# A change to a kernel

A Trainium2 kernel in Tile for eight cores. Each change is traced through the code before it is run; then its result is given, and at the end why.

## The inputs

From the reference program:

~~~python
D_MODEL = 1024
BATCH = 1
SEQ = 512
DEPTH = 1
CTX_LEN = 256
GRID_W = 64
NORM_EPS = 1e-6
A_GROUPS = 8
A_WIDTH = 1024
A_GW = A_WIDTH // A_GROUPS
A_CHUNK = 128
B_HEADS = 8
B_HEAD_DIM = 128
B_WIDTH = B_HEADS * B_HEAD_DIM
B_CHUNK = 64
SHORT_CONV = 3
D_FF = 2816
FFN_CONV = 3
OFF_K = 0
OFF_V = OFF_K + B_WIDTH
OFF_BA = OFF_V + B_WIDTH
OFF_Q = OFF_BA + 4 * B_HEADS
OFF_Z = OFF_Q + B_WIDTH
OFF_U = OFF_Z + B_WIDTH
OFF_AV = OFF_U + A_WIDTH
OFF_GA = OFF_AV + A_WIDTH
OFF_GB = OFF_GA + D_MODEL
IN_COLS = OFF_GB + D_MODEL
STATE_COLS = OFF_Q
kernel_name = 'hybrid_gmlp_gdn_dit_block'
_first_inputs = setup_float32
_narrow_inputs = setup_float32
~~~

The reference program's inputs, by name, type and shape, before any split over the cores:

~~~text
x: bfloat16 [1, 512, 1024]
c: bfloat16 [1, 1024]
ctx: bfloat16 [1, 256, 1024]
c_ctx: bfloat16 [1024]
w_mod: bfloat16 [1, 1024, 6144]
b_mod: bfloat16 [1, 6144]
norm1_g: bfloat16 [1, 1024]
w_in: bfloat16 [1, 1024, 8224]
conv_qkv: bfloat16 [1, 3, 3072]
a_log: bfloat16 [1, 2, 8]
dt_bias: bfloat16 [1, 2, 8]
onorm_g: bfloat16 [1, 128]
w_proj_b: bfloat16 [1, 1024, 1024]
a_ln_g: bfloat16 [1, 1024]
a_ln_b: bfloat16 [1, 1024]
a_ws: bfloat16 [1, 8, 128, 128]
a_bs: bfloat16 [1, 8, 128]
w_proj_a: bfloat16 [1, 1024, 1024]
w_out: bfloat16 [1, 1024, 1024]
norm2_g: bfloat16 [1, 1024]
w_up: bfloat16 [1, 1024, 5632]
ffn_conv_w: bfloat16 [1, 3, 2816]
ffn_conv_b: bfloat16 [1, 2816]
w_down: bfloat16 [1, 2816, 1024]
final_g: bfloat16 [1024]
~~~

## The kernel

This version passes the check below. Parts that the changes do not touch are left out, as marked.

~~~python
import numpy as np
import ml_dtypes
from concourse import mybir
import concourse.bass as bass
BF = mybir.dt.bfloat16
F32 = mybir.dt.float32
I32 = mybir.dt.int32
I16 = mybir.dt.int16
ALU = mybir.AluOpType
AF = mybir.ActivationFunctionType
G8 = [list(range(8))]
EPS = 1e-6
D = 1024
NB = 1056 + 1024
OFF_K, OFF_V, OFF_BA, OFF_Q = 0, 1024, 2048, 2080
OFF_Z, OFF_U, OFF_AV, OFF_GA = 3104, 4128, 5152, 6176
A8 = ("core_a", "core_b", "hbm")
LEVELS = [1, 2, 4, 8, 16, 32, 64]
def input_shard_spec():
    return {
        "x": (None, A8, None),
        "ctx": (None, A8, None),
# ... lines 23 to 38 left out
    def add(name, m):
        nonlocal pos
        cols[name] = (pos, pos + m.shape[1])
        pos += m.shape[1]
        mats.append(m.astype(np.float32))
# ... lines 44 to 58 left out
def kernel(tc, ins, outs):
    nc = tc.nc
    V, S, T, P = nc.vector, nc.scalar, nc.tensor, nc.gpsimd
# ... lines 62 to 66 left out
    ps = es.enter_context(tc.psum_pool(name="ps", bufs=1))
    es1 = ExitStack()
    eb = es1.enter_context(tc.sbuf_pool(name="eb", bufs=1))
    def bank(name, shape, dt=F32, tag="b"):
        return ps.tile(shape, dt, name=name, tag=tag, bufs={"b": 5, "f": 2, "a": 1}[tag])
    cur = [eb]
    def tile(name, shape, dt=BF, pool=None, tag=None):
        return (pool or cur[0]).tile(shape, dt, name=name, **({"tag": tag, "bufs": 1} if tag else {}))
# ... lines 75 to 77 left out
    def C(name):
        a, b = ccol[name]
        return cst[:, a:b]
# ... lines 81 to 88 left out
    def rows(eng, t, r0, ap, n=128):
        k = ap.shape[-1] // n
        eng.dma_start(out=t[r0 : r0 + k, 0:n], in_=ap.rearrange("o (k p) -> (o k) p", p=n))
# ... lines 92 to 104 left out
    P.dma_start(out=alog[:], in_=ins["a_log"].rearrange("o d h -> o (d h)").broadcast_to([128, 2]))
    P.dma_start(out=dtb[:], in_=ins["dt_bias"].rearrange("o d h -> o (d h)").broadcast_to([128, 2]))
    cvp = tile("cvp", [3, 3, 128])
    P.dma_start(out=cvp[:], in_=ins["conv_qkv"][0].rearrange("t (w c) -> t w c", w=3)[:, :, bass.ds(pid * 128, 128)])
    nc.scalar.dma_start(out=cst[:, 256:], in_=ctab[:, 256:])
    def wslice(name, off, n=128):
        t = tile(name, [128, 8, n], tag=name)
        d = nc.sync.dma_start(out=t[:], in_=w_in[:, bass.ds(pid * n + off, n)].rearrange("(k p) f -> p k f", p=128))
        return t, d
    wk, _ = wslice("wk", OFF_K)
# ... lines 115 to 130 left out
    def ld(eng, out_, in_):
        later.append(eng.dma_start(out=out_, in_=in_))
# ... lines 133 to 151 left out
    def big(name, src, k, n, pool=None):
        t = tile(name, [128, k, n], pool=pool)
        for h in range(0, k, 2):
            later.append(nc.sync.dma_start(out=t[:, h : h + 2, :], in_=src[h * 128 : (h + 2) * 128, :].rearrange("(k p) f -> p k f", p=128)))
        return t
# ... lines 157 to 169 left out
    def open_cc(stack, tiles):
        ccx[0] = stack.enter_context(tc.collective(replica_groups=G8, shared_outs=[t[:] for t in tiles], sems=len(tiles)))
        ccx[1] = iter(ccx[0].sems)
    es2 = ExitStack()
    open_cc(es2, allout)
    def gather(dst, src, pat="R p f -> S p R f", rearr=False):
        cc = ccx[0]
        sem = next(ccx[1])
        inc = cc.remote_dma_broadcast_einops(dst, src, remote_sem=sem, **{"rearrange" if rearr else "repeat": pat})
        cc.wait_inc(sem, inc, acquire=[dst])
    def order(i_, j_, cls=mybir.DependencyClass.NoSync):
        tc.add_manual_dep(i_.ins, j_.ins.name, mybir.DependencyInfo(cls, mybir.DependencyReason.DATA), reason="order")
        return i_
    def nosync(i_, j_):
        return order(i_, j_)
    def sync(i_, j_):
        return order(i_, j_, mybir.DependencyClass.Sync)
    def warm(n, after):
        p = bank("warm", [128, 512], F32, "f")
        for _ in range(n):
            after = nosync(T.matmul(p[:], C("id"), cst[:, 0:512], start=True, stop=True), after)
        return after
    def rsqrt(x, shape, name):
        y = tile(name + "_y", shape, F32)
        t = tile(name + "_t", shape, F32)
        V.tensor_scalar(t[:].bitcast(I32), x.bitcast(I32), 1, None, ALU.logical_shift_right)
        V.tensor_scalar(y[:].bitcast(I32), t[:].bitcast(I32), -1, 0x5F3759DF, ALU.mult, ALU.add)
        for _ in range(2):
            V.scalar_tensor_tensor(t[:], x, -0.5, y[:], ALU.mult, ALU.mult)
            V.tensor_tensor(t[:], t[:], y[:], ALU.mult)
            V.scalar_tensor_tensor(y[:], t[:], 1.5, y[:], ALU.add, ALU.mult)
        return y
# ... lines 202 to 206 left out
    def power(x, shape, name, e, op0=None, s0=0.0):
        y = tile(name, shape, F32)
        if op0 is not None:
            P.tensor_scalar(y[:], x, s0, None, op0)
            x = y[:]
        return y, P.tensor_tensor(y[:], x, pws[e][0 : shape[0], 0:1].broadcast_to(shape), ALU.pow)
    sqj = tile("sqj", [96, D], tag="sqj")
    ssa = tile("ssa", [96, 2], F32)
    sq_i = S.activation(sqj[:, 0:512], xin[:, 0:512], AF.Square, accum_out=ssa[:, 0:1])
    V.tensor_tensor_reduce(sqj[:, 512:1024], xin[:, 512:1024], xin[:, 512:1024], 1.0, D * EPS, ALU.mult, ALU.add, ssa[:, 1:2])
    Yt = [[tile(f"Y{d}{l}", [128, 6, 128], pool=sb, tag=f"Y{d}{l}") for l in range(6)] for d in range(2)]
    yz = [(l, d) for l in range(6) for d in range(2)]
    zero = lambda l, d: P.memset(Yt[d][l][:].rearrange("p a b -> p (a b)").bitcast(I32), 0)
    for l, d in yz[:4]:
        zero_i = zero(l, d)
    prp = bank("prp", [128, 16], BF)
    T.transpose(prp[:], prm[:, :], cst[0:16, 0:16])
    pT = tile("pT", [128, 16], F32)
    V.tensor_copy(pT[:], prp[:])
    th = tile("cth", [128, 16], F32)
    nosync(S.activation(th[:], pT[:, 0:16], AF.Tanh, scale=0.5), sq_i)
    V.scalar_tensor_tensor(th[:], th[:], 1.0, pT[:, 0:16], ALU.add, ALU.mult)
    cT = tile("cT", [128, 8, 2], pool=sb)
# ... lines 230 to 235 left out
    xn_i = V.tensor_scalar(xn[:, 0:512], xin[:, 0:512], rsx[:], None, ALU.mult)
    xn2_i = S.activation(xn[:, 512:1024], xin[:, 512:1024], AF.Copy, scale=rsx[:])
    m1p = bank("m1p", [128, 2, 2])
    for j in range(2):
        for k in range(8):
            m1_i = T.matmul(m1p[:, j, :], wm1[:, k, j * 128 : (j + 1) * 128], cT[:, k, :], start=k == 0, stop=k == 7)
    pnp = bank("pnp", [128, 10], BF)
    nosync(T.transpose(pnp[:], prn[:, :], cst[0:10, 0:10]), m1_i)
    pN = tile("pN", [128, 10], F32)
    nosync(V.tensor_copy(pN[:], pnp[:]), xn_i)
    n1T, b1T = pN[:, 0:8], pN[:, 8:10]
    m1s = tile("m1s", [128, 2, 2], F32)
    V.tensor_tensor(m1s[:], m1p[:], b1T.unsqueeze(2).broadcast_to([128, 2, 2]), ALU.add)
    fl = lambda t: t[:].rearrange("p a b -> p (a b)")
    fl3 = lambda t: t[:].rearrange("p r a b -> p r (a b)")
    gather(m1g[:], fl(m1s))
    cxp = bank("cxp", [128, 8, 32], BF)
    for k in range(8):
        T.transpose(cxp[:, k, :], xn[64:96, k * 128 : (k + 1) * 128], cst[64:96, 64:96])
    xtp = [bank(f"xtp{i}", [128, 4, 64], BF) for i in range(2)]
    for k in range(8):
        last_t = T.transpose(xtp[k % 2][:, k // 2, :], xn[0:64, k * 128 : (k + 1) * 128], cst[0:64, 0:64])
    warm_i = warm(8, last_t)
    m1v = m1g[:].rearrange("p r (j v) -> p (r j) v", v=2)
    A1 = tile("A1", [128, 8, 2], F32)
    V.scalar_tensor_tensor(A1[:], m1v[:, 8:16, :], 1.0, n1T.unsqueeze(2).broadcast_to([128, 8, 2]), ALU.add, ALU.mult)
    xts = tile("xts", [128, 8, 64])
    cts = tile("cts", [128, 8, 32])
    ctf = tile("ctf", [128, 8, 32], F32)
    bc = lambda ap, n: ap.broadcast_to([128, 8, n])
    V.tensor_tensor(ctf[:], cxp[:], bc(A1[:, :, 1:2], 32), ALU.mult)
    V.tensor_tensor(cts[:], ctf[:], bc(m1v[:, 0:8, 1:2], 32), ALU.add)
    gather(fl3(cg), fl(cts))
    gate = None
    for k in range(8):
        if k % 2:
            ins_ = V.tensor_scalar(xts[:, k, :], xtp[k % 2][:, k // 2, :], A1[:, k, 0:1], m1v[:, k, 0:1], ALU.mult, ALU.add)
        else:
            ins_ = S.activation(xts[:, k, :], xtp[k % 2][:, k // 2, :], AF.Identity, scale=A1[:, k, 0:1], bias=m1v[:, k, 0:1])
        pgate = ins_
    gather(fl3(xg), fl(xts))
    def pg(i_):
        tc.add_manual_dep(i_.ins, pgate.ins.name, mybir.DependencyInfo(mybir.DependencyClass.Sync, mybir.DependencyReason.DATA), reason="keep the queue free")
        return i_
    def tok_mm(outf, h, nt, w, after=None):
        for t in range(nt):
            for k in range(8):
                i_ = T.matmul(outf(t), h[:, k, 128 * t : 128 * t + 128], w[:, k, :], start=k == 0, stop=k == 7)
                if after is not None:
                    order(i_, after)
        return i_
    pe = [None]
    def pe_order(i_):
        if pe[0] is not None:
            order(i_, pe[0])
        pe[0] = i_
        return i_
    def mm(o, l, r, start, stop):
        return pe_order(T.matmul(o, l, r, start=start, stop=stop))
    def tr(o, i_):
        return pe_order(T.transpose(o, i_, C("id")))
    fills = []
    def fill(n):
        for _ in range(min(n, len(fills))):
            fills.pop(0)()
    hx = tile("hx", [128, 8, 512])
    hc = tile("hc", [128, 8, 256])
    for k in range(8):
        hc_i = P.tensor_copy(hc[:, k, :].rearrange("p (r f) -> p r f", r=8), cg[:, :, k, :])
        hg_i = hc_i if k == 0 else hg_i
    for d in later:
        sync(d, hg_i)
    wbs = tile("wbs", [128, 8, 4])
    wbs_i = pg(P.tensor_copy(wbs[:].unsqueeze(3), wba[:].rearrange("p k (c h) -> p k c h", h=8)[:, :, :, bass.ds(pid, 1)]))
    nosync(wbs_i, hc_i)
    for l, d in yz[4:]:
        nosync(zero(l, d), wbs_i)
    for k in range(8):
        hx_i = V.tensor_copy(hx[:, k, :].rearrange("p (r f) -> p r f", r=8), xg[:, :, k, :])
    cvtp = bank("cvtp", [128, 3, 4], BF, "f")
    cvT = tile("cvT", [128, 3, 3], F32)
    dg = tile("dg", [128, 9, 128])
    def proj_c(w, h, n, tag):
        st = {}
        def go(k):
            if k == 0:
                st["p"] = bank("pj", [128, n], F32, tag)
            mm(st["p"][:].rearrange("p (r f) -> p r f", r=8), w[:, k, :], h[:, :, k, :], k == 0, k == 7)
            if k == 7:
                st["r"] = eb.tile([128, n], BF, name="cvr", tag=f"cvr{n}", bufs=2)
                st["i"] = S.activation(st["r"][:], st["p"][:], AF.Copy)
        return st, [lambda k=k: go(k) for k in range(8)]
    def conv_c(st, wi, n, dst, tag, after=None):
        s2 = {}
        def go(k):
# ... lines 331 to 338 left out
            else:
                mm(y[:, 0 : n - 1], dg[:, 3 * wi + 2, :], r[:, 1:n], False, True)
                u = eb.tile([128, n], BF, name="cvu", tag=f"cvu{n}", bufs=2)
                t_ = s2["t"] = S.activation(u[:], y[:], AF.Tanh, scale=0.5)
                if after is not None:
                    nosync(t_, after[0])
                s2["v"] = V.scalar_tensor_tensor(dst, u[:], 1.0, y[:], ALU.add, ALU.mult)
        return s2, [lambda k=k: go(k) for k in range(3)]
    def run(ts):
        for t_ in ts:
            t_()
    def toks(src, n, nm, tag, evac):
        st = {}
        def go(t):
            if t == 0:
                st["tp"] = bank("tp" + nm, [128, n, 128], BF, tag)
            tr(st["tp"][:, t, :], src[:, t * 128 : (t + 1) * 128])
            if t == n - 1:
                evac(st["tp"])
        return [lambda t=t: go(t) for t in range(n)]
    def proj_tm(w, tag, st):
        def go(t, k):
            if t == 0 and k == 0:
                st["p"] = bank("pt", [128, 4, 128], F32, tag)
            st["i"] = mm(st["p"][:, t, :], hx[:, k, 128 * t : 128 * t + 128], w[:, k, :], k == 0, k == 7)
        return [lambda t=t, k=k: go(t, k) for t in range(4) for k in range(8)]
    def proj_cm(w, j0, tag, done):
        st = {}
        def go(b, k):
            if b == 0 and k == 0:
                st["p"] = bank("pu", [128, 512], F32, tag)
            mm(st["p"][:, 256 * b : 256 * b + 256].rearrange("p (r f) -> p r f", r=4), w[:, k, j0 : j0 + 128], xg[:, 4 * b : 4 * b + 4, k, :], k == 0, k == 7)
            if b == 1 and k == 7:
                done(st["p"])
        return [lambda b=b, k=k: go(b, k) for b in range(2) for k in range(8)]
# ... lines 374 to 383 left out
    for i in range(9):
        i_ = V.tensor_scalar(dg[:, i, :], C("id"), cvT[:, i // 3, i % 3 : i % 3 + 1], None, ALU.mult)
        if i > 2:
            order(i_, hx_i)
    run(conv_c(st_kc, 0, 256, kT[:, 0:256], "b")[1])
    xrp = bank("xrp", [128, 8, 64], BF, "b")
    xrp_0 = None
    for k in range(8):
# ... lines 392 to 397 left out
    for t in range(6):
        for k in range(8):
            src = hc[:, k, 128 * t : 128 * t + 128] if t < 2 else hx[:, k, 128 * t - 256 : 128 * t - 128]
            mm(bap[:, t, :], src, wbs[:, k, :], k == 0, k == 7)
    za = tile("za", [128, 6, 2], F32)
    V.tensor_tensor(za[:], bap[:, :, 2:4], dtb[:].unsqueeze(1).broadcast_to([128, 6, 2]), ALU.add)
    zab = tile("zab", [128, 6, 2], F32)
    zab_i = V.scalar_tensor_tensor(zab[:], za[:], -1.0, za[:], ALU.mult, ALU.min)
    tb = tile("tb", [128, 6, 2], F32)
    tb_i = S.activation(tb[:], bap[:, :, 0:2], AF.Tanh, scale=0.5)
    ze_i = S.activation(zab[:], zab[:], AF.Exp)
    kcv, t_ = conv_c(st_kx, 0, 512, kT[:, 256:768], "b")
# ... lines 410 to 414 left out
    zln = tile("zln", [128, 6, 2], F32)
    ln_i = nosync(S.activation(zln[:], zab[:], AF.Ln, bias=1.0), kcv["t"])
    nosync(ln_i, tb_i)
    lexp_i = nosync(S.activation(one1[:], one1[:], AF.Exp), ln_i)
# ... lines 419 to 426 left out
    for t in range(6):
        mm(ssp[:, t : t + 1], sq[:, t, :], C("ones")[:, 0:1], True, True)
    kss = tile("rkss", [128, 6], F32)
    V.tensor_scalar(kss[:], ssp[:], 4 * EPS, None, ALU.add)
    rk2 = tile("rk2", [128, 6], F32)
    V.reciprocal(rk2[:], kss[:])
    njs = tile("njs", [128, 2, 6], F32)
    V.tensor_tensor(njs[:], beta[:], rk2[:].unsqueeze(1).broadcast_to([128, 2, 6]), ALU.mult)
    kk = []
    for t0, n in ((0, 4), (4, 2)):
        b_ = bank("kk", [128, n, 128])
        for t in range(n):
            c = slice((t0 + t) * 128, (t0 + t + 1) * 128)
            mm(b_[:, t, :], kT[:, c], kT[:, c], True, True)
        kk.append(b_)
    kkj = tile("kkj", [128, 2, 6, 128], tag="kkj")
    kj = lambda d, a, n: njs[:, d, a : a + n].unsqueeze(2).broadcast_to([128, n, 128])
    ka_i = V.tensor_tensor(kkj[:, 0, 0:4, :], kk[0][:], kj(0, 0, 4), ALU.mult)
    kb_i = V.tensor_tensor(kkj[:, 0, 4:6, :], kk[1][:], kj(0, 4, 2), ALU.mult)
    V.scalar_tensor_tensor(zln[:], za[:], 0.0, zln[:], ALU.max, ALU.add)
    g = tile("g", [128, 2, 6], F32)
    g_i = V.scalar_tensor_tensor(
        g[:].rearrange("p d t -> p t d"), zln[:], -1.0, eal[:].unsqueeze(1).broadcast_to([128, 6, 2]), ALU.mult, ALU.mult
    )
    for i_ in (ka_i, kb_i):
# ... lines 452 to 456 left out
    E = tile("E", [128, 2, 6, 128])
    gf = g[:].rearrange("p d t -> p (d t)")
    for d in range(2):
        for t in range(6):
            i_ = (P if d == 1 and t > 2 else V).tensor_scalar(gt[:, d, t, :], C("tb" if d else "tf"), g[:, d, t : t + 1], None, ALU.mult)
            if d == 0:
                gtd_i = i_
            if not (d == 1 and t > 2):
                gtv_i = i_
            else:
                gtp_i = i_
    gh = tile("gh", [128, 12])
# ... lines 469 to 473 left out
    irk, _ = power(qk4[:], [128, 6], "irk", 0.5)
    for d in range(2):
        e0 = bank("e0", [128, 2, 128])
        st = C("sb" if d else "sf")
        mm(e0[:], st, gt[:, d, 0:2, :], True, True)
        S.activation(E[:, d, 0:2, :], e0[:], AF.Exp)
        e1 = bank("e1", [128, 4, 128])
        mm(e1[:], C("id"), C("nb" if d else "nf").unsqueeze(1).broadcast_to([128, 4, 128]), True, False)
        mm(e1[:], st, gt[:, d, 2:6, :], False, True)
        e_i = S.activation(E[:, d, 2:6, :], e1[:], AF.Exp)
        if d == 0:
            run(t_av[16:24])
    for t in (4, 5):
        nosync(S.activation(kkj[:, 1, t, :], kk[1][:, t - 4, :], AF.Copy, scale=njs[:, 1, t : t + 1]), e_i)
    for i_ in (ka_i, kb_i):
        nosync(i_, gtv_i)
    order(V.tensor_tensor(kkj[:, 1, 0:4, :], kk[0][:], kj(1, 0, 4), ALU.mult), gtv_i)
    cup = bank("cup", [128, 36])
    for o, m_, a, n in ((0, "tf", 0, 6), (6, "tb", 6, 6), (12, "sf", 0, 6), (18, "sb", 6, 6), (24, "ones", 0, 12)):
        mm(cup[:, o : o + n], C(m_), gh[:, a : a + n], True, False)
        mm(cup[:, o : o + n], C(m_), gl[:, a : a + n], False, True)
# ... lines 495 to 497 left out
    MT = tile("MT", [128, 2, 6, 128])
# ... lines 499 to 501 left out
    nex_i = P.tensor_scalar(nex[:], ex[:, 0], -1.0, None, ALU.mult)
    js = tile("js", [128, 2, 6], F32)
    P.tensor_scalar(js[:], njs[:], -1.0, None, ALU.mult)
    jx = tile("jx", [128, 2, 6], F32)
    P.tensor_tensor(jx[:], js[:], ex[:, 1], ALU.mult)
    run(t_av[24:32])
    va = tile("va", [128, 4, 128])
    lst = tile("lst", [128, 2, 4], F32)
    for t in range(4):
        g_i = S.activation(va[:, t, :], av["p"][:, t, :], AF.Gelu_apprx_tanh, accum_out=lst[:, 0, t : t + 1])
        nosync(g_i, ex_i)
    gelu_i = [g_i]
    Ti = [tile(f"Ti{d}", [128, 6, 128]) for d in range(2)]
    Ri = [tile(f"Ri{d}", [128, 6, 128]) for d in range(2)]
    idb = C("id").unsqueeze(1).broadcast_to([128, 6, 128])
    for d in range(2):
        nosync(P.tensor_copy(Ti[d][:], idb), hc_i)
        nosync(P.tensor_copy(Ri[d][:], idb), hc_i)
    def half(ap, hi, s):
        v = ap.rearrange("p m (b h s) -> p m b h s", h=2, s=s)
        return v[:, :, :, 1 if hi else 0, :]
    def wide(ap, s):
        return ap.rearrange("p (b s) -> p b s", s=s).unsqueeze(1).broadcast_to([128, 6, 64 // s, s])
    chains = {}
    def chained(key, i_):
        if key in chains:
            order(i_, chains[key])
        chains[key] = i_
        return i_
    def first_level(d):
        tcol = half(Ti[d][:], d == 1, 1)
        yp = bank("yp", [128, 6, 64, 1])
        for m in range(6):
            mm(yp[:, m], MT[:, d, m, :], tcol[:, m], True, True)
        chained("v", V.copy_predicated(tcol, wide(C(f"{'mb' if d else 'mf'}1").bitcast(I16), 1), yp[:]))
    def first_r(d):
        rcol, msk = half(Ri[d][:], d == 0, 1), C(f"{'mf' if d else 'mb'}1")
        if d:
            return chained("v", V.copy_predicated(rcol, wide(msk.bitcast(I16), 1), half(MT[:, d], d == 0, 1)))
        r1 = tile(f"r1{d}", [128, 6, 64, 1])
        P.tensor_tensor(r1[:], half(MT[:, d], d == 0, 1), wide(msk, 1), ALU.mult)
        return P.tensor_tensor(rcol, rcol, r1[:], ALU.add)
    Ys = {}
    def step_y(d, s):
        Y = Yt[d][LEVELS.index(s) - 1]
        tcol = half(Ti[d][:], d == 1, s)
        yp = bank("yp", [128, 6, 64 // s, s])
        for m in range(6):
            mm(yp[:, m], MT[:, d, m, :], tcol[:, m], True, True)
        chained("v", V.tensor_tensor(half(Y[:], d == 1, s), yp[:], wide(C(f"{'mb' if d else 'mf'}{s}"), s), ALU.mult))
        Ys[d] = Y
    pend = {}
    def pre_z(d, s):
        if s < 64:
            tcol = half(Ti[d][:], d == 1, s)
            zp = pend["z", d] = bank("zp", [128, 6, 64 // s, s])
            if d:
                mm(zp[:], C("id"), tcol, True, False)
    def step_z(d, s):
        if s == 64:
            return
        tcol, yc = half(Ti[d][:], d == 1, s), half(Ys[d][:], d == 1, s)
        zp = pend["z", d]
        for m in range(6):
            mm(zp[:, m], Ri[d][:, m, :], yc[:, m], d == 0, d == 0 or m == 5)
        if d:
            chained("s", S.copy(tcol, zp[:]))
        else:
            chained("v", V.tensor_tensor(tcol, tcol, zp[:], ALU.add))
    def step_w(d, s):
        rcol = half(Ri[d][:], d == 0, s)
        wp = bank("wp", [128, 6, 64 // s, s])
        if d:
            mm(wp[:], C("id"), rcol, True, False)
        for m in range(6):
            mm(wp[:, m], Ys[d][:, m, :], rcol[:, m], d == 0, d == 0 or m == 5)
        if d:
            chained("s", S.copy(rcol, wp[:]))
        else:
            chained("v", V.tensor_tensor(rcol, rcol, wp[:], ALU.add))
    ktok = tile("ktok", [128, 6, 128])
# ... lines 583 to 587 left out
    QK = tile("QK", [128, 2, 4, 128], tag="xn")
    QKj = tile("QKj", [128, 2, 4, 128])
    qss = tile("rqss", [128, 4], F32)
    rq2 = tile("rq2", [128, 4], F32)
    col = lambda ap, n: ap.unsqueeze(2).broadcast_to([128, n, 128])
    def ev_k(tp):
        S.copy(ktok[:], tp[:])
        for d in range(2):
            nosync(P.tensor_tensor(nkg[:, d], ktok[:], col(nex[:, d], 6), ALU.mult), r0_i)
        for d in range(2):
            P.tensor_tensor(kd[:, d], ktok[:], col(jx[:, d], 6), ALU.mult)
    def ev_v(tp):
        for t in range(6):
            S.activation(vs[:, t, :], tp[:, t, :], AF.Copy, scale=irk[:, t : t + 1])
    def ev_q(tp):
        S.copy(qtok[:], tp[:])
        for d in range(2):
            P.tensor_tensor(qg[:, d], qtok[:], col(ex[:, 0, d, 2:6], 4), ALU.mult)
    qn = {}
    def q_norm(t):
        if t == 0:
            sq = tile("rqsq", [128, 4, 128])
            V.tensor_tensor(sq[:].rearrange("p t f -> p (t f)"), qT[:], qT[:], ALU.mult)
            qn["sq"], qn["p"] = sq, bank("rqssp", [128, 4], F32, "f")
        mm(qn["p"][:, t : t + 1], qn["sq"][:, t, :], C("ones")[:, 0:1], True, True)
        if t == 3:
            V.tensor_scalar(qss[:], qn["p"][:], 4 * EPS, None, ALU.add)
            V.tensor_scalar(rq2[:], qss[:], 16384.0 * EPS, None, ALU.mult)
    def qk_mm(t):
        if t == 0:
            qn["k"] = bank("qk", [128, 4, 128], F32, "f")
        mm(qn["k"][:, t, :], kT[:, (t + 2) * 128 : (t + 3) * 128], qT[:, t * 128 : (t + 1) * 128], True, True)
    def qk_done(d, h):
        for t in (2 * h, 2 * h + 1):
            S.activation(QKj[:, d, t, :], qn["k"][:, t, :], AF.Copy, scale=js[:, d, t + 2 : t + 3])
        if h:
            P.tensor_tensor(QK[:, d], QKj[:, d], E[:, d, 2:6, :], ALU.mult)
    st_q, t_q = proj_c(wq, xg, 512, "f")
    lt = {}
    awT = tile("awT", [128, 128])
    pB = tile("pB", [128, 34], F32, pool=sb)
    sc = tile("sc", [128, 128])
    def mix_a():
        p = bank("awp", [128, 128], BF, "f")
        tr(p[:], aw[:])
        S.copy(awT[:], p[:])
    def mix_b():
        p = bank("scp", [128, 128], F32, "f")
        mm(p[:], lnb[:], awT[:], True, False)
        mm(p[:], C("ones")[0:1, :], absr[:], False, True)
        S.copy(sc[:], p[:])
    def late_a():
        p = bank("prbp", [128, 34], BF, "f")
        pe_order(T.transpose(p[:, 0:21], prb[:], cst[0:21, 0:21]))
        for j in range(3):
            pe_order(T.transpose(p[:, 22 + 4 * j : 26 + 4 * j], ffp[:, j * 128 : (j + 1) * 128], cst[0:4, 0:4]))
        S.copy(pB[:, 0:21], p[:, 0:21])
        S.copy(pB[:, 22:34], p[:, 22:34])
    zs_ = {}
    t_z = proj_tm(wz, "a", zs_)
    zz = tile("zz", [128, 4, 128])
    zt = tile("zt", [128, 4, 128])
    def z_done():
        p = zs_["p"]
        S.activation(zt[:], p[:], AF.Tanh, scale=0.5)
        V.scalar_tensor_tensor(zz[:].rearrange("p t f -> p (t f)"), zt[:].rearrange("p t f -> p (t f)"), 1.0, p[:].rearrange("p t f -> p (t f)"), ALU.add, ALU.mult)
        P.tensor_tensor(zz[:], zz[:], ong[:].unsqueeze(1).broadcast_to([128, 4, 128]), ALU.mult)
    def zf(n):
        return [t_z.pop(0) for _ in range(n)]
# ... lines 657 to 682 left out
    for n_, s in enumerate(LEVELS[1:]):
# ... lines 684 to 699 left out
        if n_ == 0:
            vsq = tile("vsq", [128, 128])
            for t in range(4):
                S.activation(vsq[:], va[:, t, :], AF.Square, accum_out=lst[:, 1, t : t + 1])
            gather(lsg[:], fl(lst))
    uT = tile("uT", [128, 512])
    gs = tile("gs", [128, 2, 512], tag="wk")
    t_u = proj_cm(wu, 0, "f", lambda p: S.activation(uT[:], p[:], AF.Gelu_apprx_tanh))
    def g_done(p, j):
        S.activation(gs[:, j, :], p[:], AF.Tanh, scale=0.5)
        gather(gag[j][:], gs[:, j, :], "R p (S f) -> S p R f", True)
    t_g = [t_ for j in range(2) for t_ in proj_cm(wg, j * 128, "f", lambda p, j=j: g_done(p, j))]
    A2 = tile("A2", [128, 8], F32, pool=sb)
    vln = tile("vln", [128, 4, 128])
    us = tile("us", [128, 4, 128])
    m2v = m2g[:].rearrange("p r j -> p (r j)")
    def late_m(j):
        if j == 0:
            lt["m"] = bank("m2p", [128, 4], F32, "a")
        for k in range(8):
            mm(lt["m"][:, j : j + 1], wm2[:, k, j * 128 : (j + 1) * 128], cT[:, k, 0:1], k == 0, k == 7)
    def late_done():
        m2s = tile("m2s", [128, 4], F32)
        V.tensor_tensor(m2s[:], lt["m"][:], pB[:, 16:20], ALU.add)
        gather(m2g[:], m2s[:])
        V.scalar_tensor_tensor(A2[:], m2v[:, 16:24], 1.0, pB[:, 0:8], ALU.add, ALU.mult)
    def ln_stats():
        lsum = tile("lsum", [128, 8], F32)
        nosync(V.tensor_reduce(lsum[:], lsg[:].rearrange("p r f -> p f r"), axis=mybir.AxisListType.X, op=ALU.add), lt['sv'])
        V.tensor_scalar(lsum[:], lsum[:], 1.0 / D, None, ALU.mult)
        lvar = tile("lvar", [128, 4], F32)
        P.tensor_tensor(lvar[:], lsum[:, 0:4], lsum[:, 0:4], ALU.mult)
        P.tensor_tensor(lvar[:], lsum[:, 4:8], lvar[:], ALU.subtract)
        lrs, _ = power(lvar[:], [128, 4], "lrs", -0.5, ALU.add, EPS)
        lt['s'], lt['r'] = lsum, lrs
    def ln_apply():
        lsum, lrs = lt['s'], lt['r']
        for t in range(4):
            nosync(V.tensor_scalar(vln[:, t, :], va[:, t, :], lsum[:, t : t + 1], lrs[:, t : t + 1], ALU.subtract, ALU.mult), lt['on'])
    def mix_c():
        p = bank("smp", [128, 4, 128], F32, "f")
        for t in range(4):
            mm(p[:, t, :], vln[:, t, :], awT[:], True, True)
        V.scalar_tensor_tensor(us[:], p[:], pB[:, 20:21], sc[:].unsqueeze(1).broadcast_to([128, 4, 128]), ALU.mult, ALU.add)
        V.tensor_tensor(us[:].rearrange("p t f -> p (t f)"), us[:].rearrange("p t f -> p (t f)"), uT[:], ALU.mult)
        gather(usg[:], us[:].rearrange("p t f -> p (t f)"), "R p (S f) -> S p R f", True)
    WU = tile("WU", [128, 2, 6, 256])
    AT = tile("AT", [128, 2, 6, 128], tag="gt")
    GT = tile("GT", [128, 2, 4, 128], tag="sqj")
    St = tile("St", [128, 2, 6, 128], tag="kkj")
    orders = ([0, 1, 2, 3, 4, 5], [1, 0, 5, 4, 3, 2])
    def wu_part(i):
        for d in range(2):
            m0 = min(orders[d][i], orders[d][i + 1])
            wu_p = bank("wup", [128, 2, 256])
            for e in range(2):
                mm(wu_p[:, e, 0:128], Ri[d][:, m0 + e, :], nkg[:, d, m0 + e, :], True, True)
                mm(wu_p[:, e, 128:256], Ri[d][:, m0 + e, :], vs[:, m0 + e, :], True, True)
            (S.copy if d else V.tensor_copy)(WU[:, d, m0 : m0 + 2, :], wu_p[:])
    def at_part(i):
        if not 0 < i < 5:
            return
        for d in range(2):
            m = orders[d][i]
            ap_ = bank("atp", [128, 128])
            mm(ap_[:], WU[:, d, m, 0:128], kd[:, d, m, :], True, True)
            V.scalar_tensor_tensor(AT[:, d, m, :], C("id"), ex[:, 2, d, m : m + 1], ap_[:], ALU.mult, ALU.add)
    def st_part(i):
        for d in range(2):
            m = orders[d][i]
            sp = bank("sp", [128, 128])
            mm(sp[:], kd[:, d, m, :], WU[:, d, m, 128:256], True, i == 0)
            if i > 0:
                mm(sp[:], AT[:, d, m, :], St[:, d, m, :], False, True)
            nxt = orders[d][i + 1]
            if d:
                S.copy(St[:, d, nxt, :], sp[:])
            else:
                lt["sv"] = V.tensor_copy(St[:, d, nxt, :], sp[:])
    def gt_part(i):
        for d in range(2):
            m = orders[d][i]
            gp = bank("gtp", [128, 128])
            mm(gp[:], qg[:, d, m - 2, :], C("id"), True, False)
            mm(gp[:], WU[:, d, m, 0:128], QK[:, d, m - 2, :], False, True)
            S.copy(GT[:, d, m - 2, :], gp[:])
    so = tile("so", [128, 4], F32)
    osq = tile("osq", [128, 2, 128])
    on = tile("on", [128, 4, 128])
    ops = {}
    def out_part(t):
        op = ops[t] = bank("op", [128, 128])
        mm(op[:], QK[:, 0, t, :], WU[:, 0, t + 2, 128:256], True, False)
        mm(op[:], QK[:, 1, t, :], WU[:, 1, t + 2, 128:256], False, False)
        mm(op[:], GT[:, 0, t, :], St[:, 0, t + 2, :], False, False)
        mm(op[:], GT[:, 1, t, :], St[:, 1, t + 2, :], False, True)
        S.activation(osq[:, t % 2], op[:], AF.Square, accum_out=so[:, t : t + 1])
        lt['on'] = V.tensor_tensor(on[:, t, :], op[:], zz[:, t, :], ALU.mult)
    fill(len(fills))
# ... lines 799 to 835 left out
    ors = tile("ors", [128, 4], F32)
    P.tensor_tensor(ors[:, 1:3], om[:, 1:3], pws[-0.5][:, 0:1].broadcast_to([128, 2]), ALU.pow)
    om3, so3, rq3, or3 = [t_[:, 0:4:3] for t_ in (om, so, rq2, ors)]
    P.tensor_tensor(om3, so3, rq3, ALU.add)
    P.tensor_tensor(or3, om3, pws[-0.5][:, 0:1].broadcast_to([128, 2]), ALU.pow)
    dgo = tile("dgo", [128, 4, 128])
    for t in (1, 2, 0, 3):
        V.tensor_scalar(dgo[:, t, :], C("id"), ors[:, t : t + 1], 64.0 * 128.0**-0.5, ALU.mult, ALU.mult)
    fill(6)
    otp = bank("otp", [128, 512])
# ... lines 846 to 848 left out
    S.copy(oT[:, 0:256], otp[:, 0:256])
    S.copy(oT[:, 256:512], otp[:, 256:512])
    gather(og[:], oT[:], "R p (S f) -> S p R f", True)
    for j in range(4):
        late_m(j)
        fill(2)
    late_done()
    fill(len(fills))
    wu_src = ins["w_up"][0].rearrange("(k p) f -> p k f", p=128)
    yts = [(d, l) for l in range(6) for d in range(2)]
    def ytile(i_, name, shape):
        return tile(name, shape, pool=sb, tag="Y%d%d" % yts[i_])
    wup = [[], []]
    for e in range(2):
        for i in range(4):
            t_ = ytile(4 * e + i, f"wup{e}{i}", [128, 2, 352])
            nc.sync.dma_start(out=t_[:], in_=wu_src[:, 2 * i : 2 * i + 2, bass.ds(pid * 352 + 2816 * e, 352)])
            wup[e].append(t_)
    wdt = []
    for i in range(4):
        t_ = ytile(8 + i, f"wd{i}", [128, 3, 256])
        c = slice(256 * i, 256 * i + 256)
        nc.sync.dma_start(out=t_[:, 0:2, :], in_=ins["w_down"][0][0:256, c].rearrange("(k p) f -> p k f", p=128))
        nc.sync.dma_start(out=t_[0:96, 2, :], in_=ins["w_down"][0][256:352, c])
        wdt.append(t_)
    wupk = lambda e, k, a, n: wup[e][k // 2][:, k % 2, a : a + n]
    def proj64(w, src, tag):
        p = bank("p64", [128, 8, 64], F32, tag)
        for c in range(8):
            for k in range(8):
                mm(p[:, c, :], w[:, k, c * 128 : (c + 1) * 128], src[:, k, :], k == 0, k == 7)
        return p
    yap = proj64(wpa, usg, "f")
    mixa = tile("mixa", [128, 8, 64], pool=sb)
    mixa_i = V.scalar_tensor_tensor(mixa[:], gag[0][:], 1.0, yap[:], ALU.add, ALU.mult)
    es2.close()
    es1.close()
    lb = es.enter_context(tc.sbuf_pool(name="lb", bufs=1, reuse_waits="tile"))
    cur[0] = lb
    later.clear()
    mixb = tile("mixb", [128, 8, 64])
    x1 = tile("x1", [128, 8, 64], F32)
    xa = tile("xa", [128, 8, 64])
    q2 = tile("n2q", [128, 8, 64])
    act = [tile(f"act{h}", [128, 3, 256]) for h in range(2)]
    zpart = [tile(f"zpart{h}", [128, 8, 256]) for h in range(2)]
    h2g = [tile(f"h2g{i}", [128, 8, 2, 64]) for i in range(4)]
    zg = [tile(f"zg{h}", [128, 8, 8, 32]) for h in range(2)]
    fin = [tile(f"fin{h}", [32, 8, D]) for h in range(2)]
    r2g = tile("r2g", [128, 8, 64], F32)
    open_cc(es, h2g + [r2g] + zg + fin)
    hv = [slice(0, 4), slice(4, 8)]
    zero2 = tile("zero2", [128, 2, 64])
    V.memset(zero2[:], 0.0)
    sh2 = tile("sh2", [128, 8])
    V.tensor_copy(sh2[:], m2v[:, 8:16])
    gH = tile("gH", [128, 8], F32)
    V.tensor_scalar(gH[:], m2v[:, 0:8], 0.5, None, ALU.mult)
    gA = tile("gA", [128, 8], F32)
    V.tensor_tensor(gA[:], gH[:], A2[:], ALU.mult)
    xA = tile("xA", [128, 8, 64], F32)
    P.tensor_tensor(xA[:], xT[:], A2[:].unsqueeze(2).broadcast_to([128, 8, 64]), ALU.mult)
    def proj64h(w, src, h):
        p = bank("p64", [128, 4, 64])
        for c in range(4):
            for k in range(8):
                mm(p[:, c, :], w[:, k, (4 * h + c) * 128 : (4 * h + c + 1) * 128], src[:, k, :], k == 0, k == 7)
        return p
    for h in range(2):
        p = proj64h(wpb, og, h)
        V.scalar_tensor_tensor(mixb[:, hv[h]], gag[1][:, hv[h]], 1.0, p[:], ALU.add, ALU.mult)
        V.tensor_tensor(mixb[:, hv[h]], mixa[:, hv[h]], mixb[:, hv[h]], ALU.add)
    pq = [bank("p64q", [128, 2, 64]) for _ in range(4)]
    for h in range(4):
        mm(pq[h][:], C("id"), zero2[:], True, False)
    for kh in range(2):
        for h in range(4):
            p = pq[h]
            ks = (2 * h, 2 * h + 1)
            for k2 in ks:
                for k in range(4 * kh, 4 * kh + 4):
                    mm(p[:, k2 % 2, :], wo[:, k, k2 * 128 : (k2 + 1) * 128], mixb[:, k, :], False, k == 7 and k2 % 2 == 1)
            if kh == 0:
                continue
            for k2 in ks:
                V.scalar_tensor_tensor(xa[:, k2, :], p[:, k2 % 2, :], gA[:, k2 : k2 + 1], xA[:, k2, :], ALU.mult, ALU.add)
            gather(fl3(h2g[h]), xa[:, 2 * h : 2 * h + 2, :].rearrange("p a b -> p (a b)"))
            for k2 in ks:
                S.activation(x1[:, k2, :], p[:, k2 % 2, :], AF.Copy, scale=gH[:, k2 : k2 + 1])
    for h in range(2):
        V.tensor_tensor(x1[:, hv[h]], x1[:, hv[h]], xT[:, hv[h]], ALU.add)
        S.activation(q2[:, hv[h]], x1[:, hv[h]], AF.Square)
    cab = tile("cab", [128, 2, 3], F32)
    V.memset(cab[:], 0.0)
    cap = bank("cap", [128, 2, 3, 64], F32, "f")
    for e in range(2):
        for j in range(3):
            n = 128 if j < 2 else 96
            for k in range(8):
                mm(cap[0:n, e, j, :], wupk(e, k, j * 128, n), sh2[:, k : k + 1].broadcast_to([128, 64]), k == 0, k == 7)
    pp = bank("n2p", [128, 64])
    for k in range(8):
        n2_i = mm(pp[:], C("ones"), q2[:, k, :], k == 0, k == 7)
    n2m = tile("n2m", [128, 64], F32)
    n2m_i = V.tensor_scalar(n2m[:], pp[:], 1.0 / D, EPS, ALU.mult, ALU.add)
    r2 = rsqrt(n2m[:], [128, 64], "n2")
    gather(r2g[:], r2[:])
    V.tensor_copy(cab[:, :, 0:2], cap[:, :, 0:2, 0])
    V.tensor_copy(cab[0:96, :, 2:3], cap[0:96, :, 2:3, 0])
    pv = pB[:, 22:34].rearrange("p (j t) -> p j t", t=4)
    ca = cab[:, 0, :]
    aB = tile("aB", [128, 3], F32)
    V.tensor_tensor(aB[:], pv[:, :, 0], pv[:, :, 1], ALU.add)
    V.tensor_tensor(aB[:], aB[:], pv[:, :, 2], ALU.add)
    V.tensor_tensor(aB[:], aB[:], ca, ALU.mult)
    V.tensor_tensor(aB[:], aB[:], pv[:, :, 3], ALU.add)
    aE = tile("aE", [128, 2, 3], F32)
    for h in range(2):
        V.scalar_tensor_tensor(aE[:, h, :], pv[:, :, 2 * h], -1.0, ca, ALU.mult, ALU.mult)
        V.tensor_tensor(aE[:, h, :], aE[:, h, :], aB[:], ALU.add)
    for h in range(2):
        b0 = 31 * h
        for j in range(3):
            n = 128 if j < 2 else 96
            pa = bank("fa", [128, 8, 33])
            for k in range(8):
                mm(pa[0:n], wupk(0, k, j * 128, n), h2g[k // 2][:, :, k % 2, b0 : b0 + 33], k == 0, k == 7)
            pb = bank("fb", [128, 8, 32])
            for k in range(8):
                mm(pb[0:n], wupk(1, k, j * 128, n), h2g[k // 2][:, :, k % 2, 32 * h : 32 * h + 32], k == 0, k == 7)
            u = lb.tile([128, 8, 33], F32, name="fa_u", tag="fa_u", bufs=2)
            V.tensor_tensor(u[0:n], pa[0:n], r2g[0:n, :, b0 : b0 + 33], ALU.mult)
            a = lb.tile([128, 8, 32], F32, name="fa_s", tag="fa_s", bufs=2)
            cw = [pv[0:n, j, t : t + 1] for t in range(4)]
            S.activation(a[0:n], u[0:n, :, h : h + 32], AF.Identity, scale=cw[1], bias=aB[0:n, j : j + 1])
            e0_ = 31 * h
            S.activation(a[0:n, :, e0_ : e0_ + 1], u[0:n, :, 32 * h : 32 * h + 1], AF.Identity, scale=cw[1], bias=aE[0:n, h, j : j + 1])
            if h == 0:
                V.scalar_tensor_tensor(a[0:n, :, 1:32], u[0:n, :, 0:31], cw[0], a[0:n, :, 1:32], ALU.mult, ALU.add)
                V.scalar_tensor_tensor(a[0:n], u[0:n, :, 1:33], cw[2], a[0:n], ALU.mult, ALU.add)
            else:
                V.scalar_tensor_tensor(a[0:n], u[0:n, :, 0:32], cw[0], a[0:n], ALU.mult, ALU.add)
                V.scalar_tensor_tensor(a[0:n, :, 0:31], u[0:n, :, 2:33], cw[2], a[0:n, :, 0:31], ALU.mult, ALU.add)
            ga = lb.tile([128, 256], BF, name="ga", tag="ga", bufs=2)
            S.activation(ga[0:n], a[0:n].rearrange("p r f -> p (r f)"), AF.Gelu_apprx_tanh)
            bb = lb.tile([128, 8, 32], F32, name="fb_s", tag="fb_s", bufs=2)
            V.tensor_tensor(bb[0:n], pb[0:n], r2g[0:n, :, 32 * h : 32 * h + 32], ALU.mult)
            bf = bb[0:n].rearrange("p r f -> p (r f)")
            if h == 1 and j == 2:
                V.scalar_tensor_tensor(act[h][0:n, j, :], bf, cab[0:n, 1, j : j + 1], ga[0:n], ALU.add, ALU.mult)
            else:
                P.tensor_scalar(bf, bf, cab[0:n, 1, j : j + 1], None, ALU.add)
                P.tensor_tensor(act[h][0:n, j, :], bf, ga[0:n], ALU.mult)
    for h in range(2):
        for c in range(8):
            dp = bank("dp", [128, 256])
            for j in range(3):
                n = 128 if j < 2 else 96
                mm(dp[:], wdt[c // 2][0:n, j, c % 2 * 128 : c % 2 * 128 + 128], act[h][0:n, j, :], j == 0, j == 2)
            if c % 2:
                S.activation(zpart[h][:, c, :], dp[:], AF.Copy, scale=m2v[:, 24 + c : 25 + c])
            else:
                V.tensor_scalar(zpart[h][:, c, :], dp[:], m2v[:, 24 + c : 25 + c], None, ALU.mult)
        gather(zg[h][:], zpart[h][:], "R p c (S f) -> S p R c f", True)
    for h in range(2):
        t0 = slice(32 * h, 32 * h + 32)
        zs = bank("zs", [128, 8, 32], F32, "f")
        for r in range(8):
            T.matmul(zs[:], C("id"), zg[h][:, r], start=r == 0, stop=r == 7)
        x2 = tile(f"x2{h}", [128, 8, 32], F32)
        V.tensor_tensor(x2[:], zs[:], x1[:, :, t0], ALU.add)
        q3 = tile(f"q3{h}", [128, 8, 32])
        S.activation(q3[:], x2[:], AF.Square)
        xo = tile(f"xo{h}", [128, 8, 32])
        V.tensor_tensor(xo[:], x2[:], pB[:, 8:16].unsqueeze(2).broadcast_to([128, 8, 32]), ALU.mult)
        s3 = bank("s3", [32, 1], F32, "f")
        for k in range(8):
            T.matmul(s3[:], q3[:, k, :], C("ones")[:, 0:1], start=k == 0, stop=k == 7)
        m3 = tile(f"m3{h}", [32, 1], F32)
        V.tensor_scalar(m3[:], s3[:], 1.0 / D, EPS, ALU.mult, ALU.add)
        r3, _ = power(m3[:], [32, 1], f"r3{h}", -0.5)
        fps = [bank(f"fp{i}", [32, 4, 128], BF, "bf"[i]) for i in range(2)]
        for k in range(8):
            T.transpose(fps[k // 4][:, k % 4, :], xo[:, k, :], C("id"))
        fo = tile(f"fo{h}", [32, 8, 128])
        V.tensor_scalar(fo[:, 0:4], fps[0][:], r3[:], None, ALU.mult)
        fo_i = S.activation(fo[:, 4:8], fps[1][:], AF.Copy, scale=r3[:])
        gather(fin[h][:], fo[:].rearrange("p a b -> p (a b)"))
    for h in range(2):
        o_i = nc.sync.dma_start(out=out[0].rearrange("(r h p) d -> h p r d", h=2, p=32)[h], in_=fin[h][:])
        sync(o_i, fo_i)
    es.close()
~~~

## The check

Each version is built for the chip and then run in the instruction-level simulator with its race detector on. The run must end, and the outputs must be finite and agree with the reference within bounds. A version can fail by a data race, a semaphore race, a deadlock, NaN or inf, wrong values, a read of memory that it has not written, or a refusal by the build. The simulator fills memory that was never written with NaN and refuses most reads of bytes that still belong to an earlier tile. Tile gives a tile its slot at its first write; tiles of one tag take their slots in the order in which the code first writes them, while other ready work may be reordered; a deadlock over slots is found when the kernel is built.

## Change 1, to the kernel above

~~~diff
--- before.py
+++ after.py
@@ -891,9 +891,9 @@
     xa = tile("xa", [128, 8, 64])
     q2 = tile("n2q", [128, 8, 64])
     act = [tile(f"act{h}", [128, 3, 256]) for h in range(2)]
-    zpart = [tile(f"zpart{h}", [128, 8, 256]) for h in range(2)]
+    zpart = [tile("zpart0", [128, 8, 256])] + [tile(f"zpart1{i}", [128, 4, 256]) for i in range(2)]
     h2g = [tile(f"h2g{i}", [128, 8, 2, 64]) for i in range(4)]
-    zg = [tile(f"zg{h}", [128, 8, 8, 32]) for h in range(2)]
+    zg = [tile("zg0", [128, 8, 8, 32])] + [tile(f"zg1{i}", [128, 8, 4, 32]) for i in range(2)]
     fin = [tile(f"fin{h}", [32, 8, D]) for h in range(2)]
     r2g = tile("r2g", [128, 8, 64], F32)
     open_cc(es, h2g + [r2g] + zg + fin)
@@ -966,75 +966,100 @@
     for h in range(2):
         V.scalar_tensor_tensor(aE[:, h, :], pv[:, :, 2 * h], -1.0, ca, ALU.mult, ALU.mult)
         V.tensor_tensor(aE[:, h, :], aE[:, h, :], aB[:], ALU.add)
-    for h in range(2):
-        b0 = 31 * h
-        for j in range(3):
-            n = 128 if j < 2 else 96
-            pa = bank("fa", [128, 8, 33])
-            for k in range(8):
-                mm(pa[0:n], wupk(0, k, j * 128, n), h2g[k // 2][:, :, k % 2, b0 : b0 + 33], k == 0, k == 7)
-            pb = bank("fb", [128, 8, 32])
-            for k in range(8):
-                mm(pb[0:n], wupk(1, k, j * 128, n), h2g[k // 2][:, :, k % 2, 32 * h : 32 * h + 32], k == 0, k == 7)
-            u = lb.tile([128, 8, 33], F32, name="fa_u", tag="fa_u", bufs=2)
-            V.tensor_tensor(u[0:n], pa[0:n], r2g[0:n, :, b0 : b0 + 33], ALU.mult)
-            a = lb.tile([128, 8, 32], F32, name="fa_s", tag="fa_s", bufs=2)
-            cw = [pv[0:n, j, t : t + 1] for t in range(4)]
-            S.activation(a[0:n], u[0:n, :, h : h + 32], AF.Identity, scale=cw[1], bias=aB[0:n, j : j + 1])
-            e0_ = 31 * h
-            S.activation(a[0:n, :, e0_ : e0_ + 1], u[0:n, :, 32 * h : 32 * h + 1], AF.Identity, scale=cw[1], bias=aE[0:n, h, j : j + 1])
-            if h == 0:
-                V.scalar_tensor_tensor(a[0:n, :, 1:32], u[0:n, :, 0:31], cw[0], a[0:n, :, 1:32], ALU.mult, ALU.add)
-                V.scalar_tensor_tensor(a[0:n], u[0:n, :, 1:33], cw[2], a[0:n], ALU.mult, ALU.add)
-            else:
-                V.scalar_tensor_tensor(a[0:n], u[0:n, :, 0:32], cw[0], a[0:n], ALU.mult, ALU.add)
-                V.scalar_tensor_tensor(a[0:n, :, 0:31], u[0:n, :, 2:33], cw[2], a[0:n, :, 0:31], ALU.mult, ALU.add)
-            ga = lb.tile([128, 256], BF, name="ga", tag="ga", bufs=2)
-            S.activation(ga[0:n], a[0:n].rearrange("p r f -> p (r f)"), AF.Gelu_apprx_tanh)
-            bb = lb.tile([128, 8, 32], F32, name="fb_s", tag="fb_s", bufs=2)
-            V.tensor_tensor(bb[0:n], pb[0:n], r2g[0:n, :, 32 * h : 32 * h + 32], ALU.mult)
-            bf = bb[0:n].rearrange("p r f -> p (r f)")
-            if h == 1 and j == 2:
-                V.scalar_tensor_tensor(act[h][0:n, j, :], bf, cab[0:n, 1, j : j + 1], ga[0:n], ALU.add, ALU.mult)
-            else:
-                P.tensor_scalar(bf, bf, cab[0:n, 1, j : j + 1], None, ALU.add)
-                P.tensor_tensor(act[h][0:n, j, :], bf, ga[0:n], ALU.mult)
-    for h in range(2):
-        for c in range(8):
-            dp = bank("dp", [128, 256])
-            for j in range(3):
-                n = 128 if j < 2 else 96
-                mm(dp[:], wdt[c // 2][0:n, j, c % 2 * 128 : c % 2 * 128 + 128], act[h][0:n, j, :], j == 0, j == 2)
-            if c % 2:
-                S.activation(zpart[h][:, c, :], dp[:], AF.Copy, scale=m2v[:, 24 + c : 25 + c])
-            else:
-                V.tensor_scalar(zpart[h][:, c, :], dp[:], m2v[:, 24 + c : 25 + c], None, ALU.mult)
-        gather(zg[h][:], zpart[h][:], "R p c (S f) -> S p R c f", True)
-    for h in range(2):
-        t0 = slice(32 * h, 32 * h + 32)
-        zs = bank("zs", [128, 8, 32], F32, "f")
+    HN = [128, 128, 96]
+    def up_a(h, j):
+        b0, n = 31 * h, HN[j]
+        pa = bank("fa", [128, 8, 33])
+        for k in range(8):
+            mm(pa[0:n], wupk(0, k, j * 128, n), h2g[k // 2][:, :, k % 2, b0 : b0 + 33], k == 0, k == 7)
+        u = lb.tile([128, 8, 33], F32, name="fa_u", tag="fa_u", bufs=2)
+        V.tensor_tensor(u[0:n], pa[0:n], r2g[0:n, :, b0 : b0 + 33], ALU.mult)
+        a = lb.tile([128, 8, 32], F32, name="fa_s", tag="fa_s", bufs=2)
+        cw = [pv[0:n, j, t : t + 1] for t in range(4)]
+        S.activation(a[0:n], u[0:n, :, h : h + 32], AF.Identity, scale=cw[1], bias=aB[0:n, j : j + 1])
+        e0_ = 31 * h
+        S.activation(a[0:n, :, e0_ : e0_ + 1], u[0:n, :, 32 * h : 32 * h + 1], AF.Identity, scale=cw[1], bias=aE[0:n, h, j : j + 1])
+        if h == 0:
+            V.scalar_tensor_tensor(a[0:n, :, 1:32], u[0:n, :, 0:31], cw[0], a[0:n, :, 1:32], ALU.mult, ALU.add)
+            V.scalar_tensor_tensor(a[0:n], u[0:n, :, 1:33], cw[2], a[0:n], ALU.mult, ALU.add)
+        else:
+            V.scalar_tensor_tensor(a[0:n], u[0:n, :, 0:32], cw[0], a[0:n], ALU.mult, ALU.add)
+            V.scalar_tensor_tensor(a[0:n, :, 0:31], u[0:n, :, 2:33], cw[2], a[0:n, :, 0:31], ALU.mult, ALU.add)
+        ga = lb.tile([128, 256], BF, name="ga", tag="ga", bufs=2)
+        S.activation(ga[0:n], a[0:n].rearrange("p r f -> p (r f)"), AF.Gelu_apprx_tanh)
+        return ga
+    def up_b(h, j, ga):
+        n = HN[j]
+        pb = bank("fb", [128, 8, 32])
+        for k in range(8):
+            mm(pb[0:n], wupk(1, k, j * 128, n), h2g[k // 2][:, :, k % 2, 32 * h : 32 * h + 32], k == 0, k == 7)
+        bb = lb.tile([128, 8, 32], F32, name="fb_s", tag="fb_s", bufs=2)
+        V.tensor_tensor(bb[0:n], pb[0:n], r2g[0:n, :, 32 * h : 32 * h + 32], ALU.mult)
+        bf = bb[0:n].rearrange("p r f -> p (r f)")
+        if h == 1 and j:
+            V.scalar_tensor_tensor(act[h][0:n, j, :], bf, cab[0:n, 1, j : j + 1], ga[0:n], ALU.add, ALU.mult)
+        else:
+            P.tensor_scalar(bf, bf, cab[0:n, 1, j : j + 1], None, ALU.add)
+            P.tensor_tensor(act[h][0:n, j, :], bf, ga[0:n], ALU.mult)
+    def down(h, c, dp, js):
+        for j in js:
+            mm(dp[:], wdt[c // 2][0 : HN[j], j, c % 2 * 128 : c % 2 * 128 + 128], act[h][0 : HN[j], j, :], j == 0, j == 2)
+        if 2 not in js:
+            return
+        z = zpart[1 + c // 4][:, c % 4, :] if h else zpart[0][:, c, :]
+        if c % 2:
+            S.activation(z, dp[:], AF.Copy, scale=m2v[:, 24 + c : 25 + c])
+        else:
+            V.tensor_scalar(z, dp[:], m2v[:, 24 + c : 25 + c], None, ALU.mult)
+    x2, q3, xo, fo = [[tile(f"{nm}{h}", [128, 8, 32] if nm != "fo" else [32, 8, 128], F32 if nm == "x2" else BF) for h in range(2)] for nm in ("x2", "q3", "xo", "fo")]
+    def zsum(h, z, c):
+        n = c.stop - c.start
+        zs = bank("zs", [128, n, 32], F32, "f")
         for r in range(8):
-            T.matmul(zs[:], C("id"), zg[h][:, r], start=r == 0, stop=r == 7)
-        x2 = tile(f"x2{h}", [128, 8, 32], F32)
-        V.tensor_tensor(x2[:], zs[:], x1[:, :, t0], ALU.add)
-        q3 = tile(f"q3{h}", [128, 8, 32])
-        S.activation(q3[:], x2[:], AF.Square)
-        xo = tile(f"xo{h}", [128, 8, 32])
-        V.tensor_tensor(xo[:], x2[:], pB[:, 8:16].unsqueeze(2).broadcast_to([128, 8, 32]), ALU.mult)
+            mm(zs[:], C("id"), z[:, r], r == 0, r == 7)
+        V.tensor_tensor(x2[h][:, c], zs[:], x1[:, c, 32 * h : 32 * h + 32], ALU.add)
+        S.activation(q3[h][:, c], x2[h][:, c], AF.Square)
+        V.tensor_tensor(xo[h][:, c], x2[h][:, c], pB[:, 8 + c.start : 8 + c.stop].unsqueeze(2).broadcast_to([128, n, 32]), ALU.mult)
+    def final(h):
         s3 = bank("s3", [32, 1], F32, "f")
         for k in range(8):
-            T.matmul(s3[:], q3[:, k, :], C("ones")[:, 0:1], start=k == 0, stop=k == 7)
+            mm(s3[:], q3[h][:, k, :], C("ones")[:, 0:1], k == 0, k == 7)
         m3 = tile(f"m3{h}", [32, 1], F32)
         V.tensor_scalar(m3[:], s3[:], 1.0 / D, EPS, ALU.mult, ALU.add)
         r3, _ = power(m3[:], [32, 1], f"r3{h}", -0.5)
-        fps = [bank(f"fp{i}", [32, 4, 128], BF, "bf"[i]) for i in range(2)]
+        fps = [bank(f"fp{i}", [32, 4, 128], BF, "af"[i]) for i in range(2)]
         for k in range(8):
-            T.transpose(fps[k // 4][:, k % 4, :], xo[:, k, :], C("id"))
-        fo = tile(f"fo{h}", [32, 8, 128])
-        V.tensor_scalar(fo[:, 0:4], fps[0][:], r3[:], None, ALU.mult)
-        fo_i = S.activation(fo[:, 4:8], fps[1][:], AF.Copy, scale=r3[:])
-        gather(fin[h][:], fo[:].rearrange("p a b -> p (a b)"))
-    for h in range(2):
-        o_i = nc.sync.dma_start(out=out[0].rearrange("(r h p) d -> h p r d", h=2, p=32)[h], in_=fin[h][:])
-        sync(o_i, fo_i)
+            tr(fps[k // 4][:, k % 4, :], xo[h][:, k, :])
+        V.tensor_scalar(fo[h][:, 0:4], fps[0][:], r3[:], None, ALU.mult)
+        fo_i = S.activation(fo[h][:, 4:8], fps[1][:], AF.Copy, scale=r3[:])
+        gather(fin[h][:], fo[h][:].rearrange("p a b -> p (a b)"))
+        return fo_i
+    for j in range(3):
+        up_b(0, j, up_a(0, j))
+    up_b(1, 0, up_a(1, 0))
+    for c in range(8):
+        down(0, c, bank("dp", [128, 256]), (0, 1, 2))
+    gather(zg[0][:], zpart[0][:], "R p c (S f) -> S p R c f", True)
+    g1, g2 = up_a(1, 1), up_a(1, 2)
+    up_b(1, 1, g1)
+    zsum(0, zg[0], slice(0, 8))
+    up_b(1, 2, g2)
+    dps = [bank("dp", [128, 256]) for _ in range(5)]
+    for c in range(5):
+        down(1, c, dps[c], (0, 1))
+    final(0)
+    for c in range(8):
+        if c < 5:
+            down(1, c, dps[c], (2,))
+        else:
+            down(1, c, bank("dp", [128, 256]), (0, 1, 2))
+        if c % 4 == 3:
+            z = 1 + c // 4
+            gather(zg[z][:], zpart[z][:], "R p c (S f) -> S p R c f", True)
+    o = out[0].rearrange("(r h p) d -> h p r d", h=2, p=32)
+    nc.sync.dma_start(out=o[0], in_=fin[0][:])
+    for i in range(2):
+        zsum(1, zg[1 + i], slice(4 * i, 4 * i + 4))
+    final(1)
+    nc.sync.dma_start(out=o[1], in_=fin[1][:])
     es.close()
~~~

### Trace

1. The diff, in order.
   - `zpart[1]` [128,8,256] becomes two tiles [128,4,256]; `zg[1]` [128,8,8,32] becomes two [128,8,4,32]. `open_cc` receives the longer list.
   - The up loop becomes `up_a` and `up_b` (tags fa_u, fa_s, ga, fb_s; PSUM "b"). For h=1, `act` j=1 moves from P to V.
   - The down loop becomes `down`, with a list `js`, so an accumulation group can be split.
   - `x2, q3, xo, fo` are named earlier. `zsum` adds by column slice, `final` holds the norm, and fp0 moves from tag "b" to "a".
   - A new driver interleaves the halves. Both `sync(o_i, fo_i)` are gone, and the first output DMA is traced before the second half's sum.

2. Sizes. Old zpart1: 8·256·2 = 4096 B per partition; new: 2·(4·256·2) = 4096 B. Old zg1: 8·8·32·2 = 4096 B; new: 2·2048 B. x2, q3, xo and fo keep their shapes and dtypes: x2 takes F32 through `nm == "x2"`, the rest BF. The names zpart10, zpart11, zg10, zg11, x20 to fo1 are all distinct, so no `bufs=1` tag is shared by accident. Space does not grow.

3. Does each gather still get a semaphore? `sems=len(tiles)`: 4 h2g + 1 r2g + 3 zg + 2 fin = 10. Calls of `next(ccx[1])`: four h2g, r2g, zg[0], fin[0], zg[1], zg[2], fin[1] = 10. Each is used once, so no wait can be met by another gather's increments. The iterator does not run out.

4. Gather shapes. In `"R p c (S f) -> S p R c f"` a source [128,4,256] gives S=8, f=32 and a destination [128,8,4,32], which is zg[1] and zg[2]. At c=3, z=1+0=1; at c=7, z=1+1=2. `down` writes `zpart[1 + c // 4][:, c % 4, :]`: c=0 to zpart[1] row 0, c=3 to row 3, c=4 to zpart[2] row 0, c=7 to row 3. All four rows are written before each send in trace order, and the tile dependencies cover them.

5. Are the ga slots enough while g1 and g2 are both held? First writes are (0,0),(0,1),(0,2),(1,0),(1,1),(1,2). With two slots, the fifth needs the third released by `up_b(0,2)`, and the sixth needs the fourth released by `up_b(1,0)`. Both calls are traced earlier, and neither waits on g1 or g2. fa_u and fa_s are finished inside `up_a`; fb_s inside `up_b`. No slot cycle appears.

6. Arithmetic of the up part. Each (h,j) is reached once: (0,0..2), (1,0), then a(1,1), a(1,2), b(1,1), b(1,2). For h=1, j=1, V computes (bf + cab)·ga on 128 partitions. Its operands bf, ga and cab all start at partition 0, so the start quadrants agree. `act[1][:, 1, :]` is the same value that P's two instructions gave.

7. PSUM "b", five banks. `dps` holds five tiles, each opened by j=0 with start and followed by j=1. The earlier occupants are fa and fb of half 1 and the eight dp of half 0. Each is released by V or S reads that need no later PE work: fb(1,2) is read by `V.tensor_tensor`, for example. Could `final(0)` then need a sixth "b" bank? s3 is "f", and fps takes `"af"[i]`, hence "a" and "f". None is "b". Next, `down(1, 0, dps[0], (2,))` completes bank 0 and V reads it. The tile for c=5 takes a released bank; by then the finishing matmuls of c=0 to 4 are ahead of it in the PE chain. The build's slot search finds an order.

8. Do the split groups survive? The Trainium skill's PSUM page says a `first_mm` clears bits of its whole bank over the quadrants it writes. The other starts between j=1 and j=2 of dps[c] are those of other dps tiles, s3 and the transposes. `bank` pads every tile to its own bank, so none lies in an open one. For j=2, `j == 0` is false and stop is true: the sum accumulates onto the j=0,1 partial. For full calls `(0,1,2)` nothing differs from before. The early return `if 2 not in js` keeps a partial from being evacuated.

9. Tag "a": one slot. The last earlier user in the printed lines is m2p, read in `late_done`. fp0 of `final(0)` is read by V; fp0 of `final(1)` waits for that read. Its bytes are 4·128·2 = 1024, within a bank. Tag "f": zs(0), s3, fp1, zs, zs, s3, fp1 over two slots, each with its own reader. s3 is read by the V instruction making m3 and does not wait for fp1. No hold-and-wait arises.

10. `zsum`. For half 0, n=8, z is zg[0]. For half 1, i=0: slice(0,4), zg[1], n=4; i=1: slice(4,8), zg[2]. `z[:, r]` is [128,4,32], matching zs. x1 is sliced by c and 32:64; pB columns 8:12 and then 12:16 match the old 8:16. q3[1] and xo[1] are complete in all eight columns before `final(1)` reads k=0..7. V takes only one PSUM tensor, zs. No byte of them is read unwritten.

11. Could cores wait on each other? PE stops at `zsum(0)` until every core's zg[0] arrives. Each core sends zg[0] after `down(0, ·)`, which needs only h2g, r2g and weights. fin[0] needs zg[0] only. zg[1] and zg[2] need up and down of half 1, which may stand behind fin work on a queue, but no earlier send depends on them. With the same order on each core, every wait has its sends earlier, so no circle forms even if waits share an in-order queue.

12. Removed waits. `sync(o_i, fo_i)` delayed both output DMAs until the last fo activation. Does the DMA from fin[0] lose the order that makes its bytes valid? `gather` calls `cc.wait_inc(sem, inc, acquire=[dst])` on fin[0], and the DMA reads `fin[0][:]`, so the data dependency on that acquire remains. fin[1] is another tile, and o[0] and o[1] name disjoint rows (h selects 32-row blocks), so early issue overlaps nothing. If the first DMA's wait blocks its queue, it waits for fin[0], whose sends already precede it by step 11.

13. Reuse of early-pool memory by lb. The new shared tiles are in the `open_cc` list like the old ones, so remote writes fall under the same collective. The remote helper's internals are not printed, but no new kind of call is used.

14. Weighing. No fault was found in counts, shapes, slots or accumulation. The riskiest new access is the late j=2 matmul into five open banks with `final(0)` in between, closed by `fps = [bank(..., "af"[i]) ...]` and s3 in "f". Next is the early read of fin[0], closed by `acquire=[dst]`. The expectation is a pass, with leftover risk in the unseen collective and scheduler behaviour.

Verdict before the run: it passes the check (chance of passing: 84 in 100).

### Result

The version passed the check.

## Why change 1 passed

A near version deadlocked:

~~~text
concourse.bass_interp.DeadlockException: Deadlock detected!
Tile fp0_2057 (needed by I-2059, InstMatmult from kernel.py::296) is waiting for a slot of tag 'b' of pool 'ps' (bufs=5); all of that tag's slots are held by dp_2029, dp_2030, dp_2031, dp_2032, dp_2033.
If the tiles on a line above must be live at the same time, raise bufs= for their tag or give some of them another tag.
Core 0, ins I-2060, InstMatmult from kernel.py::296 deadlocked waiting for instruction I-2059, InstMatmult from kernel.py::296 to start in instruction I-2060
Core 0, ins I-2061, InstMatmult from kernel.py::296 deadlocked waiting for instruction I-2060, InstMatmult from kernel.py::296 to start in instruction I-2061
[cut]
~~~

From that version to this one:

~~~diff
--- before.py
+++ after.py
@@ -1028,5 +1028,5 @@
         V.tensor_scalar(m3[:], s3[:], 1.0 / D, EPS, ALU.mult, ALU.add)
         r3, _ = power(m3[:], [32, 1], f"r3{h}", -0.5)
-        fps = [bank(f"fp{i}", [32, 4, 128], BF, "bf"[i]) for i in range(2)]
+        fps = [bank(f"fp{i}", [32, 4, 128], BF, "af"[i]) for i in range(2)]
         for k in range(8):
             tr(fps[k // 4][:, k % 4, :], xo[h][:, k, :])
~~~

The risky place is the middle of half 1. `dps = [bank("dp", [128, 256]) for _ in range(5)]` names five tiles of tag "b". Their first matmuls, in `down(1, c, dps[c], (0, 1))`, take all five banks, and that call leaves each sum unfinished, and `final(0)` is traced before `down(1, c, dps[c], (2,))`. `mm` and `tr` both go through `pe_order`, so the finishing matmuls cannot move ahead of the transposes in `final(0)`. No "b" slot can be freed before those transposes have run.

What keeps this right is `"af"[i]`: `fp0` takes the single "a" bank, whose last printed user `m2p` is read in `late_done`. `s3` and `fp1` use the two "f" banks. `final(0)` therefore needs no sixth "b" bank.

The near version had `"bf"[i]`. Its message says that `fp0_2057` waits for tag 'b' (bufs=5), held by `dp_2029` to `dp_2033`, and that later matmuls wait for I-2059 to start. Those five tiles are the open `dps`, and their j=2 matmuls stand behind the transposes in the PE chain. The message says that the five tiles hold the slots. That a slot is freed only after its tile's last access is inferred from it, since the check states only when a slot is given. The cycle is read from the code.

The split sums also hold: each live tile has its own bank, so another group's `first_mm`, which the Trainium skill's PSUM page limits to its own bank, leaves their bits alone.

The trace in hindsight. Step 7 decided it, by asking for the sixth "b" bank and closing it with `"af"[i]`; step 8 covered the open sums.

Step 11 is false twice. "which needs only h2g, r2g and weights": `down(0, ...)` also scales by `m2v`, from the `m2g` gather, and `act` uses `cab` and values from `pB`. "fin[0] needs zg[0] only": through `pe_order`, `final(0)` also stands behind half 1's up matmuls and the partial `down(1, c, dps[c], (0, 1))` for c = 0 to 4. No circle follows, since those need no later send.

Step 7's "The build's slot search finds an order" was asserted; the pass settles it. Step 13 rested on unprinted helper internals. The pass of the check settles slots (at the build), races and values (in the simulator), not behaviour on the chip (not run).

To carry over. When accumulation groups are left open across other work on an ordered matmul chain, count the slots they hold per tag and check that no tile first written in between needs a slot of a tag they fill.
